# A change to a kernel

A Trainium2 kernel in raw Bass. Each change is traced through the code before it is run; then its result is given, and at the end why.

## The inputs

From the reference program:

~~~python
D_MODEL = 1024
BATCH = 1
SEQ = 256
DEPTH = 1
ATTN_HEAD_DIM = 64
ATTN_Q_HEADS = 16
ATTN_KV_HEADS = 2
ATTN_GROUP = ATTN_Q_HEADS // ATTN_KV_HEADS
ATTN_WIDTH = ATTN_Q_HEADS * ATTN_HEAD_DIM
ATTN_KV_WIDTH = ATTN_KV_HEADS * ATTN_HEAD_DIM
WINDOW = 128
ATTN_BLOCK = 128
HGRN_EXPAND = 128
HGRN_HEADS = D_MODEL // HGRN_EXPAND
HGRN_K = HGRN_EXPAND
HGRN_V = D_MODEL // HGRN_HEADS
HGRN_KEY_WIDTH = HGRN_HEADS * HGRN_K
HGRN_WIDTH = HGRN_HEADS * HGRN_V
CHUNK = 64
FFN_HIDDEN = -(-(8 * D_MODEL) // (3 * 256)) * 256
EPS = 1e-6
NEG_INF = -1e30
IN_SPLITS = (ATTN_WIDTH, ATTN_KV_WIDTH, ATTN_KV_WIDTH,
             HGRN_KEY_WIDTH, HGRN_KEY_WIDTH, HGRN_WIDTH, HGRN_WIDTH,
             D_MODEL, D_MODEL)
IN_WIDTH = sum(IN_SPLITS)
D_MIX = D_MODEL
SSD_WIDTH = D_MIX // 2
ATTN_WIDTH_2 = D_MIX - SSD_WIDTH
SSD_HEAD_DIM = 64
SSD_HEADS = SSD_WIDTH // SSD_HEAD_DIM
SSD_GROUPS = 2
SSD_HPG = SSD_HEADS // SSD_GROUPS
SSD_STATE = 128
SSD_CONV = 4
SSD_CHUNK = CHUNK
def setup_inputs(seed=0):
    out = dict(first_inputs(seed))
    for name, value in second_inputs(seed + 1).items():
        if name != "x":
            out[name + "_2"] = value
    return out
def setup_inputs(seed=0):
    import zlib
    import numpy as np
    out = dict(_drawn_inputs(seed))
    spreads = {}
    factors = {'b_in': 5.032,
     'attn_sinks': 8.0,
     'hgrn_lb_logits': 8.0,
     'hgrn_norm_g': 3.268,
     'norm_mix_w_2': 2.731,
     'ssd_conv_b_2': 8.0,
     'ssd_norm_w_2': 3.632,
     'norm_ffn_w_2': 3.052,
     'd_skip_2': 21.665}
    for name, (base, spread) in spreads.items():
        noise = np.random.default_rng([zlib.crc32(name.encode()), seed]).standard_normal(out[name].shape)
        drawn = base * np.exp(spread * noise) if base else spread * noise
        out[name] = __import__('jax').numpy.asarray(drawn.astype(out[name].dtype))
    for name, factor in factors.items():
        out[name] = (out[name] * factor).astype(out[name].dtype)
    return out
~~~

## The kernel

This version passes the check below. Parts that the changes do not touch are left out, as marked.

~~~python
import itertools
from contextlib import ExitStack
import concourse.bass as bass
from concourse import mybir
F32 = mybir.dt.float32
F32R = mybir.dt.float32r
BF16 = mybir.dt.bfloat16
U32 = mybir.dt.uint32
ACT = mybir.ActivationFunctionType
ALU = mybir.AluOpType
AX_X = mybir.AxisListType.X
P = 128
D = 1024
KD = D // P
T = 256
TB = T // P
DH = 64
C = 64
# ... lines 19 to 21 left out
NEG = -1e30
NRAW, NHL = 4, 3
AHEAD = NHL - 1
KP = 4
W = 512
# ... lines 27 to 36 left out
def tm_tiles(off, width, bank=2):
    return [("tm", bank + j, off, width, j) for j in range(TB)]
def group(weights, segments, tiles, evac, operand, kblocks=KD, kbase=0):
    head = kblocks % KP
    parts = [(0, head)] * (head > 0) + [(k, KP) for k in range(head, kblocks, KP)]
    return dict(w=weights, seg=segments, tiles=tiles, evac=evac, act=operand, parts=parts, kbase=kbase)
GROUPS = {}
# ... lines 44 to 55 left out
for _i in range(NF):
    GROUPS[f"f{_i}"] = group(("w_ffn_gate", "w_ffn_up"), [(_i * 256, 256), (_i * 256, 256)], cm_tiles(), "AADD", "P1")
# ... lines 58 to 64 stand in the diff
WITH_ADA = [(_n, 0) for _n in ("ga0", "hq0", "hq1", "hf1")]
# ... lines 66 to 71 left out
GATE_OF = {1: 0, 3: 1}
# ... lines 73 to 79 left out
def timeline():
# ... lines 81 to 84 left out
    def gemm(name, *after, only=None):
        parts = len(GROUPS[name]["parts"])
        for i in range(parts) if only is None else (only,):
            tl.append(("panel", name, i))
            tl.extend(later)
            later.clear()
            if (name, i) in WITH_ADA:
                tl.append(("ada", next(ada)))
            if i == parts - 1:
                tl.extend(before_evac.get(name, []))
                tl.append(("evac", name))
                if name.rstrip("0123456789") in ("f", "u", "xs", "bc", "hf"):
                    later.append(("tail", name))
            if i < len(after):
                tl.extend(after[i])
    def X(u):
        return [("pv", u - 1)] * (u > 0) + [("scores", u)] * (u < NU1)
    def Y(u):
        return [("pt", u)]
    gemm("q0")
    gemm("q1", [("vectors",)], [("setup",)])
    gemm("kv", [], X(0))
    gemm("ga0", Y(0), X(1))
# ... lines 108 to 120 stand in the diff
    gemm("bh0", [("hE", 1), ("hsplit", 1)], only=0)
    gemm("bh1", only=0)
    gemm("bh0", [], [("merge", 0)], only=1)
# ... lines 124 to 146 left out
def build(nc, IN, out):
    TL = timeline()
    panels = [(e[1], e[2]) for e in TL if e[0] == "panel"]
# ... lines 150 to 158 left out
    for i, (kind, q) in enumerate(stream):
        slot_loads[i % NRAW] += 16 * (i >= AHEAD) * (len(GROUPS[panels[q][0]]["seg"]) if kind == "w" else 1)
        landed.append(slot_loads[i % NRAW])
    with ExitStack() as ctx:
        on = Signals()
        on.a_exp = ctx.enter_context(nc.semaphore("a_exp"))
        on.abc_psum = ctx.enter_context(nc.semaphore("abc_psum"))
        on.ada_done = ctx.enter_context(nc.semaphore("ada_done"))
        on.ada_psum = ctx.enter_context(nc.semaphore("ada_psum"))
        on.adt = ctx.enter_context(nc.semaphore("adt"))
        on.bm_psum = ctx.enter_context(nc.semaphore("bm_psum"))
        on.cb = ctx.enter_context(nc.semaphore("cb"))
        on.cb_psum = ctx.enter_context(nc.semaphore("cb_psum"))
        on.consts = ctx.enter_context(nc.semaphore("consts"))
        on.conv0 = ctx.enter_context(nc.semaphore("conv0"))
        on.conv_done = ctx.enter_context(nc.semaphore("conv_done"))
        on.dsink = ctx.enter_context(nc.semaphore("dsink"))
        on.dt_abs = ctx.enter_context(nc.semaphore("dt_abs"))
        on.dt_e = ctx.enter_context(nc.semaphore("dt_e"))
# ... lines 178 to 183 stand in the diff
        on.evac_act = ctx.enter_context(nc.semaphore("evac_act"))
        on.evac_dve = ctx.enter_context(nc.semaphore("evac_dve"))
        on.ext_done = ctx.enter_context(nc.semaphore("ext_done"))
        on.ext_out = ctx.enter_context(nc.semaphore("ext_out"))
        on.g_done = ctx.enter_context(nc.semaphore("g_done"))
        on.hE1 = ctx.enter_context(nc.semaphore("hE1"))
        on.hE2 = ctx.enter_context(nc.semaphore("hE2"))
        on.hE3 = ctx.enter_context(nc.semaphore("hE3"))
        on.hE4 = ctx.enter_context(nc.semaphore("hE4"))
        on.hE5 = ctx.enter_context(nc.semaphore("hE5"))
        on.hKk = ctx.enter_context(nc.semaphore("hKk"))
        on.hKp = ctx.enter_context(nc.semaphore("hKp"))
        on.hQp = ctx.enter_context(nc.semaphore("hQp"))
        on.hQq = ctx.enter_context(nc.semaphore("hQq"))
        on.hS = ctx.enter_context(nc.semaphore("hS"))
        on.h_final = ctx.enter_context(nc.semaphore("h_final"))
        on.hat = ctx.enter_context(nc.semaphore("hat"))
        on.hat_psum = ctx.enter_context(nc.semaphore("hat_psum"))
        on.hb_done = ctx.enter_context(nc.semaphore("hb_done"))
        on.hdl = ctx.enter_context(nc.semaphore("hdl"))
        on.hdm = ctx.enter_context(nc.semaphore("hdm"))
        on.hf_log = ctx.enter_context(nc.semaphore("hf_log"))
        on.hfin = ctx.enter_context(nc.semaphore("hfin"))
        on.hk_done = ctx.enter_context(nc.semaphore("hk_done"))
        on.hkt = ctx.enter_context(nc.semaphore("hkt"))
        on.hkt_psum = ctx.enter_context(nc.semaphore("hkt_psum"))
        on.hkv_psum = ctx.enter_context(nc.semaphore("hkv_psum"))
        on.hq_done = ctx.enter_context(nc.semaphore("hq_done"))
        on.hs_done = ctx.enter_context(nc.semaphore("hs_done"))
        on.hsh = ctx.enter_context(nc.semaphore("hsh"))
        on.in_R2 = ctx.enter_context(nc.semaphore("in_R2"))
        on.in_brow = ctx.enter_context(nc.semaphore("in_brow"))
        on.in_dtw = ctx.enter_context(nc.semaphore("in_dtw"))
        on.in_par = ctx.enter_context(nc.semaphore("in_par"))
        on.in_rel = ctx.enter_context(nc.semaphore("in_rel"))
        on.in_x = [ctx.enter_context(nc.semaphore(f"in_x{b}")) for b in range(4)]
        on.lb_diff = ctx.enter_context(nc.semaphore("lb_diff"))
        on.lb_sig = ctx.enter_context(nc.semaphore("lb_sig"))
        on.c_silu = ctx.enter_context(nc.semaphore("c_silu"))
        on.merged = ctx.enter_context(nc.semaphore("merged"))
        on.mh = ctx.enter_context(nc.semaphore("mh"))
        on.mixed = ctx.enter_context(nc.semaphore("mixed"))
        on.negmax = ctx.enter_context(nc.semaphore("negmax"))
        on.o_bcast = ctx.enter_context(nc.semaphore("o_bcast"))
        on.o_psum = ctx.enter_context(nc.semaphore("o_psum"))
        on.o_sq = ctx.enter_context(nc.semaphore("o_sq"))
        on.out_left = ctx.enter_context(nc.semaphore("out_left"))
        on.out_right = ctx.enter_context(nc.semaphore("out_right"))
        on.panel_done = ctx.enter_context(nc.semaphore("panel_done"))
        on.pool_step = ctx.enter_context(nc.semaphore("pool_step"))
        on.probs = ctx.enter_context(nc.semaphore("probs"))
        on.pt_done = ctx.enter_context(nc.semaphore("pt_done"))
        on.pt_psum = ctx.enter_context(nc.semaphore("pt_psum"))
        on.pv_psum = ctx.enter_context(nc.semaphore("pv_psum"))
        on.rt_done = ctx.enter_context(nc.semaphore("rt_done"))
        on.rd_done = ctx.enter_context(nc.semaphore("rd_done"))
        on.scores_done = ctx.enter_context(nc.semaphore("scores_done"))
        on.seg = ctx.enter_context(nc.semaphore("seg"))
        on.seg_exp = ctx.enter_context(nc.semaphore("seg_exp"))
        on.sig_part = ctx.enter_context(nc.semaphore("sig_part"))
        on.snh = ctx.enter_context(nc.semaphore("snh"))
        on.snorm_done = ctx.enter_context(nc.semaphore("snorm_done"))
        on.hat_zero = ctx.enter_context(nc.semaphore("hat_zero"))
        on.sq_done = ctx.enter_context(nc.semaphore("sq_done"))
        on.stored = ctx.enter_context(nc.semaphore("stored"))
        on.sy = ctx.enter_context(nc.semaphore("sy"))
        on.sy_psum = ctx.enter_context(nc.semaphore("sy_psum"))
        on.tile_done = ctx.enter_context(nc.semaphore("tile_done"))
        on.tmp_done = ctx.enter_context(nc.semaphore("tmp_done"))
        on.u_ready = ctx.enter_context(nc.semaphore("u_ready"))
# ... lines 254 to 256 left out
        on.uh_done = ctx.enter_context(nc.semaphore("uh_done"))
# ... lines 258 to 281 left out
        on.ysq_done = ctx.enter_context(nc.semaphore("ysq_done"))
        on.y_done = ctx.enter_context(nc.semaphore("y_done"))
        on.rb_copy = ctx.enter_context(nc.semaphore("rb_copy"))
        on.aks = ctx.enter_context(nc.semaphore("aks"))
        on.pn = ctx.enter_context(nc.semaphore("pn"))
        on.o_gain = ctx.enter_context(nc.semaphore("o_gain"))
        on.o_ln = ctx.enter_context(nc.semaphore("o_ln"))
        on.o_r = ctx.enter_context(nc.semaphore("o_r"))
# ... lines 290 to 304 left out
        on.raw = [ctx.enter_context(nc.semaphore(f"raw{i}")) for i in range(NRAW)]
        TILE, USED, EV = {}, {}, {}
# ... lines 307 to 328 left out
        def sb(name, shape, dt=F32):
            return ctx.enter_context(nc.sbuf_tensor(name, shape, dt))
# ... lines 331 to 341 left out
        pyH = at("pyH", 0, [P, KD, T], F32R)
        pyL = at("pyL", 8, [P, KD, T], F32R)
        zH = at("zH", 0, [P, KF, T], F32R)
        zL = at("zL", 22, [P, KF, T], F32R)
        def scr(kb, *dims):
            n = 1
            for d in dims:
                n *= d
            v = arena[:, int((16 + kb) * 256):int((16 + kb) * 256) + n]
            if len(dims) == 1:
                return v
            names = "abc"[:len(dims)]
            return v.rearrange(f"p ({' '.join(names)}) -> p {' '.join(names)}", **dict(zip(names[1:], dims[1:])))
# ... lines 355 to 361 stand in the diff
        hQ, hK, hB, T1, T2 = scr(38, 4, T), scr(42, 4, T), scr(46, 4, T), scr(50, 4, T), scr(54, 4, T)
        hV, hG = scr(58, TB, 512), scr(62, 4, T)
        YF = scr(66, 4, T), T1
# ... lines 365 to 371 stand in the diff
        gfin, gout = scr(64, D), scr(40, D)
        HG, OUT = scr(52, TB, D), scr(44, TB, D)
# ... lines 374 to 382 stand in the diff
        dtrow = scr(58, T)[0:8]
        XS, YS, S2, pre = sb("XS", [P, 2, TB]), sb("YS", [P, 2, TB]), sb("S2", [P, TB]), sb("pre", [P, TB])
        fetch, fetch2 = sb("fetch", [P, 32]), sb("fetch2", [P, 1])
        acc0, acc1 = sb("acc0", [P, W]), sb("acc1", [P, W])
        brow = sb("brow", [P, D])
        GATE = ((acc0[:], acc1[:]), (brow[:, 0:W], brow[:, W:D]))
        ACC = [acc0[:], acc1[:]] + [scr(28 + 2 * i, W) for i in range(8)] + [brow[:, 0:W], brow[:, W:D]]
# ... lines 390 to 393 left out
        RM, NM, DS, ES, SU, RD = (sb(n, [P, 2, 8]) for n in ("RM", "NM", "DS", "ES", "SU", "RD"))
# ... lines 395 to 399 left out
        ps = ctx.enter_context(nc.psum_tensor("ps", [P, 8, 512], F32))
# ... lines 401 to 425 left out
        def half(i):
            return slice(i * W, (i + 1) * W)
# ... lines 428 to 430 left out
            return pc(("norm_mix_g", "norm_ffn_g")[n], k) if n < 2 else (am if n == 2 else af)[:, k:k + 1]
# ... lines 432 to 437 stand in the diff
        @block.sync
        def _(sp):
            for b in range(4):
                i, j = b // 2, b % 2
                sp.dma_start(res[:, j, half(i)], IN["x"][0, j * P:(j + 1) * P, half(i)]).then_inc(on.in_x[b], 16)
# ... lines 443 to 450 left out
            for i, (kind, q) in enumerate(stream):
# ... lines 452 to 478 left out
                if i == 10:
                    sp.wait_ge(on.ext_done, 1)
                    sp.dma_start(ext_dram[:, :], ext).then_inc(on.ext_out, 16)
                if kind == "w" and panels[q] == ("f1", 0):
                    sp.wait_ge(*EV["hi1", 1])
# ... lines 484 to 500 stand in the diff
            steps = [0]
            def step(ins):
                steps[0] += 1
                ins.then_inc(on.pool_step, 1)
                pool.wait_ge(on.pool_step, steps[0])
            def select(t, cond, fill, op=ALU.is_ge):
                base_, mult, stp = cond
                step(pool.affine_select(out=t, in_=t, compare_op=op, fill=fill, base=base_,
                                        pattern=[[stp, t.shape[-1]]], channel_multiplier=mult))
# ... lines 510 to 513 left out
            step(pool.memset(ones[:], 1.0))
            step(pool.memset(identb[:], 0.0))
            select(identb[:], (0, 1, -1), 1.0, ALU.not_equal)
# ... lines 517 to 528 stand in the diff
            step(pool.memset(CL[0:C, C:P], 0.0))
            step(pool.memset(SL[:], 1.0))
            select(SL[:], (-1, 1, -1), 0.0)
# ... lines 532 to 555 left out
        def _(act):
            columns = itertools.count()
            def table(f):
                c = next(columns)
                nc.scalar.activation(fetch[:, c:c + 1], eps[:], f)
# ... lines 561 to 571 left out
            def later_hi(n, k):
                q = AHEAD + next(PIDX[p] for p in LATER if LATER[p] == n)
                i = SIDX["w", q]
                if k == 0:
                    act.wait_ge(on.raw[i % NRAW], landed[i])
                    act.wait_ge(*USED[q - NHL])
                nc.scalar.activation(wH[:, q % NHL, k:k + 1, :], raw[:, i % NRAW, k:k + 1, :],
                                     ACT.Copy).then_inc(on.later_hi if k < KP - 1 else on.w_hi, 1)
            def square(n, i, j):
# ... lines 581 to 590 left out
                nc.scalar.activation(sqj, res[:, j, half(i)], ACT.Square,
                                     accum_out=XS[:, i, j:j + 1]).then_inc(on.sq_done, 1)
                if n == 2:
                    act.wait_ge(on.y_done, 2 * i + j + 1)
                    act.wait_ge(on.sq_done, 4 * n + 2 * i + j + 1)
                    nc.scalar.activation(sqj, Y[:, j, half(i)], ACT.Square,
                                         accum_out=YS[:, i, j:j + 1]).then_inc(on.ysq_done, 1)
            def root(n, j):
# ... lines 599 to 601 left out
                else:
# ... lines 603 to 617 stand in the diff
                    for j in range(TB):
# ... lines 619 to 638 stand in the diff
                    else:
                        nc.scalar.activation(p1H[:, k], TMP[:, k], ACT.Identity,
                                             bias=shift(n, k)).then_inc(on.uh_done, 1)
# ... lines 642 to 644 left out
            def evac(name):
                g = name.rstrip("0123456789")
                i = int(name[len(g):] or 0)
                def each(dst, f, **kw):
                    for m, t in enumerate(GROUPS[name]["tiles"]):
                        if GROUPS[name]["evac"][m] == "A":
                            act.wait_ge(on.tile_done, TILE[name, m])
                            bias = {a: b(m) if callable(b) else b for a, b in kw.items()}
                            nc.scalar.activation(dst(m), ps[:, t[1], 0:T], f, **bias).then_inc(on.evac_act, 1)
# ... lines 654 to 690 left out
                elif g in ("xs", "bc"):
# ... lines 692 to 694 left out
                    each(lambda m: XR[:, m, 3:T + 3], ACT.Copy)
                    act.wait_ge(on.evac_act, EV[name, 3][1])
                    s = int(g == "bc")
# ... lines 698 to 708 stand in the diff
                        act.wait_ge(on.uconv_done, 8 * i)
                    each(lambda m: UR[:, m, 2:T + 2], ACT.Copy)
                    act.wait_ge(on.evac_act, EV[name, 3][1])
# ... lines 712 to 736 left out
            for e in TL:
# ... lines 738 to 758 left out
                elif k == "setup":
                    act.wait_ge(on.in_dtw, 16)
                    nc.scalar.activation(dtH[:], dtw, ACT.Copy).then_inc(on.dtw_hi, 1)
                elif k == "scores":
                    u = e[1]
                    kind, n, h0, nh, nk = UNITS[u]
# ... lines 765 to 775 stand in the diff
                        nc.scalar.activation(ES[:, u % 2, 0:nh], DS[:, u % 2, 0:nh], ACT.Exp).then_inc(on.esink, 1)
                elif k == "pt":
                    u = e[1]
                    act.wait_ge(on.pt_psum, u + 1)
# ... lines 780 to 782 left out
                    nc.scalar.activation(PT[:, 4:8], pt67[:, 512:1024].rearrange("p (a b) -> p a b", b=P), ACT.Copy).then_inc(on.pt_done, 1)
                elif k == "pv":
                    u = e[1]
# ... lines 786 to 792 stand in the diff
                        act.wait_ge(on.hdm, s + 1)
                        nc.scalar.activation(T2, T1, ACT.Exp).then_inc(on.hE1, 1)
                    elif e[2] == 1:
                        act.wait_ge(on.hE1, s + 1)
                        nc.scalar.activation(T1, T1, ACT.Exp, scale=-1.0).then_inc(on.hE2, 1)
# ... lines 798 to 856 left out
                elif k == "ysum":
                    table(ACT.Ln)
                    act.wait_ge(on.yss, 1)
                    nc.scalar.activation(sT[:, 0], ysum, ACT.Ln, scale=1.0 / 512, bias=eps[:, 0:1]).then_inc(on.yln, 1)
                    act.wait_ge(on.yln, 1)
                    nc.scalar.activation(sT[:, 0], sT[:, 0], ACT.Exp, scale=-0.5).then_inc(on.yrt, 1)
                elif k == "snorm":
                    for t in range(4):
# ... lines 865 to 875 stand in the diff
            steps = [0]
            def step(ins):
                steps[0] += 1
                ins.then_inc(on.dve_step, 1)
                dve.wait_ge(on.dve_step, steps[0])
            def tt(o, a, b, op):
                return v.tensor_tensor(o, a, b, op)
            def stt(o, a, s, b, op0, op1):
                return v.scalar_tensor_tensor(out=o, in0=a, scalar=s, in1=b, op0=op0, op1=op1)
            def split_lo(q):
                i = SIDX["w", q]
                nk = GROUPS[panels[q][0]]["parts"][panels[q][1]][1]
# ... lines 888 to 966 left out
            def evac(name):
# ... lines 968 to 1027 left out
                elif g == "f":
                    dve.wait_ge(on.z_ready, i)
                    for m in range(2):
# ... lines 1031 to 1040 stand in the diff
                        for m in range(4):
                            dve.wait_ge(on.conv0, 4 * s + m + 1)
                            dve.wait_ge(on.conv_done, 12 * s + max(4 * (tap - 2) + m + 1, 0))
                            stt(XC[:, 4 * s + m], XR[:, m, tap:tap + T], pc("conv_w", 8 * tap + 4 * s + m),
                                XC[:, 4 * s + m], ALU.mult, ALU.add).then_inc(on.conv_done, 1)
# ... lines 1046 to 1072 left out
            for e in TL:
# ... lines 1074 to 1085 left out
                    evac(e[1])
# ... lines 1087 to 1097 stand in the diff
                    v.tensor_scalar(negb[:], pc("b_in", 18, 8), -1.0, None, ALU.mult)
                    dve.wait_ge(on.in_rel, 16)
                    step(v.memset(ext[:, 0:P - 1], 0.0))
                    v.tensor_scalar(ext[:, 0:P - 1], ext[:, 0:P - 1], ext[:, P - 1:P], None, ALU.add).then_inc(on.ext_done, 1)
                    dve.wait_ge(on.dtw_hi, 1)
                    tt(dtL[:], dtw, dtH[:].bitcast(F32), ALU.subtract).then_inc(on.dtw_lo, 1)
                elif k == "ada":
# ... lines 1105 to 1112 left out
                    for kk in range(KP):
# ... lines 1114 to 1116 left out
                        else:
                            ins = stt(to, raw[:, i % NRAW, kk], c, to, ALU.mult, ALU.add)
# ... lines 1119 to 1124 left out
                elif k == "scores":
                    u = e[1]
                    kind, n, h0, nh, nk = UNITS[u]
                    pu = u % 2
# ... lines 1129 to 1135 stand in the diff
                        step(stt(two(RM), two(RM), 0.125, sinks, ALU.mult, ALU.max))
                    v.tensor_scalar(NM[:, pu, 0:nh], RM[:, pu, 0:nh], -1.0, None, ALU.mult).then_inc(on.negmax, 1)
                    dve.wait_ge(on.negmax, u + 1)
                    if kind == 1:
                        tt(two(DS), two(NM), sinks, ALU.add).then_inc(on.dsink, 1)
                        dve.wait_ge(on.dsink, u + 1)
                    dve.wait_ge(on.probs, u + 1)
                    if kind == 1:
# ... lines 1144 to 1164 stand in the diff
                    elif e[2] == 1:
                        if s == 0:
                            dve.wait_ge(on.scores_done, NU1)
# ... lines 1168 to 1170 left out
                        tt(hKp, hK, T1, ALU.mult).then_inc(on.hKp, 1)
                    elif e[2] == 2:
                        dve.wait_ge(on.hKp, s + 1)
                        tt(f(T1), bc[:, :, C - 1:C].broadcast_to([P, 16, C]), bc, ALU.subtract).then_inc(on.hdl, 1)
                    else:
                        dve.wait_ge(on.hE4, s + 1)
                        tt(hK, hK, T1, ALU.mult).then_inc(on.hKk, 1)
                elif k == "hA":
                    s = e[1]
                    dve.wait_ge(on.hat_zero, s + 1)
                    dve.wait_ge(on.hat_psum, s + 1)
                    for c in range(2):
                        r = slice(C * c, C * c + C)
                        v.copy_predicated(hAT[r, :, r], hmask[r, :].unsqueeze(1).broadcast_to([C, 8, C]),
                                              ps[r, 4, :].rearrange("p (a b) -> p a b", b=C)).then_inc(on.hat, 1)
                elif k == "hB":
# ... lines 1187 to 1197 stand in the diff
                                      ALU.add)
                            ins.then_inc(on.hS, 1)
# ... lines 1200 to 1285 left out
                elif k == "snorm":
                    dve.wait_ge(on.yz, 4)
                    dve.wait_ge(on.yrt, 1)
                    def low(t):
                        dve.wait_ge(on.snh, t + 1)
                        tt(pyL[:, t], sY[:, t], pyH[:, t].bitcast(F32), ALU.subtract).then_inc(on.snorm_done, 1)
                    for t in range(4):
                        stt(sY[:, t], sY[:, t], pc("ssd_norm_w", t), sT[:, 0], ALU.mult, ALU.mult).then_inc(on.ytmp, 1)
                        if t >= 2:
# ... lines 1295 to 1300 stand in the diff
                    v.memset(UR[:, :, 0:2], 0.0).then_inc(on.ur_zero, 1)
        @block.tensor
        def _(pe):
            mm = nc.tensor.matmul
            def tr(o, i):
                return nc.tensor.transpose(o, i, ident[:])
# ... lines 1307 to 1323 left out
            def gate_sum(g):
# ... lines 1325 to 1332 stand in the diff
                for x in range(count):
# ... lines 1334 to 1338 left out
            def panel(name, part):
                q = PIDX[name, part]
                g = GROUPS[name]
                k0, nk = g["parts"][part]
# ... lines 1343 to 1402 left out
            for e in TL:
# ... lines 1404 to 1406 left out
                elif k == "norm":
                    n = e[1]
                    if n == 4:
                        continue
# ... lines 1411 to 1424 stand in the diff
                    last.then_inc(on.rb_psum, 1)
# ... lines 1426 to 1432 left out
                    ada_sum(e[1])
# ... lines 1434 to 1440 stand in the diff
                        pe.wait_ge(*EV["q1", 3])
                        pe.wait_ge(on.aks, 2)
                        pe.wait_ge(*EV["kv", 0])
# ... lines 1444 to 1450 stand in the diff
                        for hh in (a, a + 1):
# ... lines 1452 to 1460 stand in the diff
                            o = sc45[:, slot(nh, hh) * nk * P:(slot(nh, hh) + 1) * nk * P]
                            if kind == 1:
# ... lines 1463 to 1469 stand in the diff
                    pe.wait_ge(on.pn, u + 1)
                    if u:
                        pe.wait_ge(on.yT_done, u)
                        pe.wait_ge(on.pt_done, u)
                    if u == NU1:
# ... lines 1475 to 1481 stand in the diff
                    kind, n, h0, nh, nk = UNITS[u]
                    pe.wait_ge(on.pt_done, u + 1)
                    if kind == 1:
# ... lines 1485 to 1487 left out
                    for pair in range(nh // 2):
                        for kb in range(nk):
                            for x in range(2):
                                hh = 2 * pair + x
# ... lines 1492 to 1496 left out
                elif k == "hA":
# ... lines 1498 to 1512 left out
                    for j in range(TB):
                        for h in range(4):
                            last = tr(ps[:, 5 + j, h * P:(h + 1) * P], hK[:, h, j * P:(j + 1) * P])
                    last.then_inc(on.hkt_psum, 1)
                elif k == "hB":
# ... lines 1518 to 1529 stand in the diff
                    pe.wait_ge(on.hat, 2 * s + 2)
                    pe.wait_ge(on.hS, 9 * s + 9)
                    pe.wait_ge(on.hQq, s + 1)
                    for j in range(TB):
                        for h in range(4):
                            o = ps[:, 4 + 3 * j, h * P:(h + 1) * P]
                            cs = slice(h * P, h * P + P)
# ... lines 1537 to 1644 left out
~~~

## The check

Each version is built for the chip and then run in the instruction-level simulator with its race detector on. The run must end, and the outputs must be finite and agree with the reference within bounds. A version can fail by a data race, a semaphore race, a deadlock, NaN or inf, wrong values, a read of memory that it has not written, or a refusal by the build. The simulator fills memory that was never written with NaN and refuses most reads of bytes that still belong to an earlier tile.

## Change 1, to the kernel above

~~~diff
--- before.py
+++ after.py
@@ -58,7 +58,7 @@
     GROUPS[f"u{_i}"] = group("w_up_2", [(_i * 256, 256), (FF + _i * 256, 256)], cm_tiles(_i % 2 * 4), "AAAA", "P1")
 for _name, _c in (("z", 0), ("xs", 512), ("bc", 1024), ("q2", 1544), ("k2", 2056)):
     GROUPS[_name] = group("w_in_2", [(_c, W)], cm_tiles(), "AAAA", "P1")
-GROUPS["v2"] = group("w_in_2", [(2568, W)], tm_tiles(0, W), "DD", "P1")
+GROUPS["v2"] = group("w_in_2", [(2568, W)], tm_tiles(0, W), "AA", "P1")
 UNITS = [(1, 0, 0, 8, 1), (1, 0, 8, 8, 1), (1, 1, 0, 4, 2), (1, 1, 4, 4, 2), (1, 1, 8, 4, 2), (1, 1, 12, 4, 2),
          (2, 0, 0, 8, 1), (2, 1, 0, 4, 2), (2, 1, 4, 4, 2)]
 NU1 = 6
@@ -108,13 +108,13 @@
     gemm("ga1", Y(1), X(2))
     gemm("hq0", Y(2), X(3))
     gemm("hf0", Y(3), X(4))
-    gemm("hi0", Y(4), X(5) + [("hprep", 0, 0)])
+    gemm("hi0", Y(4) + [("hdm", 0)], X(5) + [("hprep", 0, 0)])
     gemm("hg0", Y(5) + [("hprep", 0, 1)], X(6) + [("hprep", 0, 2)])
     gemm("gb0", [("hprep", 0, 3)], [("hA", 0)])
     gemm("gb1", [("hB", 0)], [("hC", 0)])
     gemm("hq1", [("hD", 0)], [("hE", 0)])
     gemm("hf1")
-    gemm("hi1", [("hprep", 1, 0)], [("hprep", 1, 1)])
+    gemm("hi1", [("hdm", 1), ("hprep", 1, 0)], [("hprep", 1, 1)])
     gemm("hg1", [("hprep", 1, 2)], [("hprep", 1, 3)])
     gemm("ba0", [("hA", 1)], [("hB", 1)])
     gemm("ba1", [("hC", 1)], [("hsplit", 0), ("hD", 1)])
@@ -178,6 +178,8 @@
         on.dt_ln = ctx.enter_context(nc.semaphore("dt_ln"))
         on.dt_psum = ctx.enter_context(nc.semaphore("dt_psum"))
         on.dtw_hi = ctx.enter_context(nc.semaphore("dtw_hi"))
+        on.bias_done = ctx.enter_context(nc.semaphore("bias_done"))
+        on.biased = ctx.enter_context(nc.semaphore("biased"))
         on.dtw_lo = ctx.enter_context(nc.semaphore("dtw_lo"))
         on.dve_step = ctx.enter_context(nc.semaphore("dve_step"))
         on.esink = ctx.enter_context(nc.semaphore("esink"))
@@ -355,7 +357,8 @@
         vrow, dtw, ext = scr(10, P), scr(10.5, KD, 8), scr(40, 384)[0:8]
         Y, TMP = scr(52, TB, D), scr(44, KD, T)
         aQ, aK, aKS, aV = scr(0, KD, T), scr(8, T), scr(66, T), scr(9, TB, P)
-        PR, PT = scr(12, 8, P), scr(16, 8, P)
+        PT = scr(16, 8, P)
+        PR = [scr(8, 8, P) if u == 7 else scr(12, 8, P) for u in range(9)]
         SQ = scr(50, 4, T), scr(0, 4, T)
         hQp, hKp, hAT, hKT, hS = scr(0, 4, T), scr(4, 4, T), scr(8, 8, P), scr(12, TB, 512), scr(16, 3, 512)
         GA, GB = scr(22, KD, T), scr(30, KD, T)
@@ -365,7 +368,7 @@
         XC, XR = scr(0, 8, T), scr(8, 4, T + 3)
         SG, CB, XD = scr(22, 4, 384), scr(28, 384), scr(30, TB, 512)
         sY, sZ, sT = scr(34, 4, T), scr(38, 4, T), scr(42, 4, T)
-        q2, k2, v2, R2 = scr(46, 4, T), scr(50, 4, T), scr(58, TB, 512), scr(62, 8, T)
+        q2, k2, v2, relb = scr(46, 4, T), scr(50, 4, T), scr(58, TB, 512), scr(62, 8, T)
         TG, ZT = scr(60, 2, T), scr(62, 2, T)
         UR, UC = scr(30, 4, T + 2), scr(36, 4, T)
         sqj, gt = scr(60, W), scr(62, W)
@@ -374,9 +377,9 @@
         par = sb("par", [P, NPAR])
         ident, ones = sb("ident", [P, P]), sb("ones", [P, P])
         identb = sb("identb", [P, P], BF16)
-        mask1, mask2 = sb("mask1", [P, 256], BF16), sb("mask2", [P, P], BF16)
+        mask1 = sb("mask1", [P, 256], BF16)
         hmask = sb("hmask", [P, C], U32)
-        CL, M0, M1, SL, OL, J = (sb(n, [P, P]) for n in ("CL", "M0", "M1", "SL", "OL", "J"))
+        CL, M0, M1, SL, OL = (sb(n, [P, P]) for n in ("CL", "M0", "M1", "SL", "OL"))
         UT = sb("UT", [P, P], BF16)
         reset = sb("reset", [P, T], BF16)
         R0, R1, Ra, Rb = (sb(n, [P, TB]) for n in ("R0", "R1", "Ra", "Rb"))
@@ -432,6 +435,8 @@
         def shift(n, k):
             o = (0 if n == 2 else 24) + k
             return mod[:, o:o + 1]
+        def turned(t):
+            return t.rearrange("p (n q) -> p n q", q=P)[:, :, ::-1]
         def wide(c):
             return slice(c * T, (c + 1) * T)
         block = ctx.enter_context(nc.Block())
@@ -484,17 +489,17 @@
                     sp.dma_start(brow[:], IN["gate_bias"][:, D:2 * D]).then_inc(on.in_bias, 16)
                     sp.wait_ge(on.hs_done, 4)
                     sp.dma_start(gfin, IN["norm_final_g"][0:1, :].partition_broadcast(P)).then_inc(on.in_gain, 16)
-                if kind == "w" and panels[q] == ("u1", 0):
+                if kind == "w" and panels[q] == ("u4", 0):
                     sp.wait_ge(on.u_ready, 32)
                     sp.dma_start(gout, IN["final_norm_w"][0:1, :].partition_broadcast(P)).then_inc(on.in_gain, 16)
-                if kind == "w" and panels[q] == ("bc", 1):
+                if kind == "w" and panels[q] == ("q2", 0):
                     sp.wait_ge(on.ext_out, 16)
                     sp.wait_ge(on.u_ready, 24)
-                    sp.dma_start(R2, bass.AP(ext_dram.tensor, 0, [[1, P], [384, 8], [1, T]])).then_inc(on.in_R2, 16)
-            for j in range(TB):
-                for i, ready in enumerate((on.out_left, on.out_right)):
-                    sp.wait_ge(ready, j + 1)
-                    sp.dma_start(out[0, j * P:(j + 1) * P, half(i)], OUT[:, j, half(i)]).then_inc(on.stored, 16)
+                    sp.dma_start(relb, bass.AP(ext_dram.tensor, 0, [[1, P], [384, 8], [1, T]])).then_inc(on.in_R2, 16)
+            for j, i, ready in ((0, 0, (on.out_left, 1)), (0, 1, (on.out_left, 2)), (1, 1, (on.out_right, 1)),
+                                (1, 0, (on.out_left, 3))):
+                sp.wait_ge(*ready)
+                sp.dma_start(out[0, j * P:(j + 1) * P, half(i)], OUT[:, j, half(i)]).then_inc(on.stored, 16)
             sp.wait_ge(on.stored, 32 * TB)
         @block.gpsimd
         def _(pool):
@@ -517,12 +522,8 @@
             step(pool.memset(mask1[:], 0.0))
             select(mask1[:, 0:P], (-1, -1, 1), NEG)
             select(mask1[:, P:2 * P], (0, 1, -1), NEG)
-            step(pool.memset(mask2[:], 0.0))
-            step(pool.memset(mask2[0:C, C:P], NEG))
             step(pool.memset(reset[:], 1.0))
             step(pool.memset(reset[:, 0:T:C], 0.0))
-            step(pool.memset(J[:], 0.0))
-            select(J[:], (-(P - 1), 1, 1), 1.0, ALU.not_equal)
             step(pool.memset(UT[:], 1.0))
             select(UT[:], (0, -1, 1), 0.0)
             step(pool.tensor_copy(CL[:], UT[:]))
@@ -603,15 +604,28 @@
                     act.wait_ge(on.sq_done, 4 * n + 3 + j)
                 nc.scalar.activation(R0[:, j:j + 1], S2[:, j:j + 1] if n == 2 else XS[:, 1, j:j + 1], ACT.Sqrt,
                                      scale=1.0 / D, bias=pre[:, j:j + 1]).then_inc(on.rt_done, 1)
+            def gate(g, i):
+                act.wait_ge(on.gate_psum, 2 * g + i + 1)
+                nc.scalar.activation(GATE[g][i], ps[:, 2 * g + i, :], ACT.Copy).then_inc(on.gate_done, 1)
+            def store(j):
+                for i in range(2 - j):
+                    act.wait_ge(on.rd_done, 8 + j + 1)
+                    act.wait_ge(on.hg_done, 2 * i + j + 1)
+                    nc.scalar.activation(OUT[:, j, half(i)], HG[:, j, half(i)], ACT.Copy,
+                                         scale=R1[:, j:j + 1]).then_inc(on.out_left, 1)
             def norm(n):
                 table(ACT.Sqrt)
                 if n == 0:
                     for j in range(TB):
                         square(0, 0, j)
                 for j in range(TB):
+                    if j and n in GATE_OF:
+                        gate(GATE_OF[n], 0)
                     square(n, 1, j)
                     if n != 2:
                         root(n, j)
+                    if j == 0 and n == 4:
+                        store(0)
                 if n == 4:
                     return
                 if n == 2:
@@ -619,20 +633,19 @@
                         root(n, j)
                 if n == 0:
                     first_hi(0, 0, 1)
+                if n in GATE_OF:
+                    gate(GATE_OF[n], 1)
                 act.wait_ge(on.rb_psum, n + 1)
                 nc.scalar.activation(rbs, rb, ACT.Copy).then_inc(on.rb_copy, 1)
-                if n in GATE_OF:
-                    g = GATE_OF[n]
-                    act.wait_ge(on.gate_psum, g + 1)
-                    for i in range(2):
-                        nc.scalar.activation(GATE[g][i], ps[:, 2 * g + i, :], ACT.Copy).then_inc(on.gate_done, 1)
                 for k in range(KD):
                     if n == 0 and 0 < k < 4:
                         first_hi(0, k, 1)
                     elif n == 0 and k in (4, 5):
                         first_hi(1, 2 * k - 8, 2)
-                    elif n and k < KP:
-                        later_hi(n, k)
+                    elif n and 0 < k <= KP:
+                        later_hi(n, k - 1)
+                    if n == 1 and k == KD - 1:
+                        table(ACT.Silu)
                     act.wait_ge(on.tmp_done, 8 * n + k + 1)
                     if n < 2:
                         nc.scalar.activation(p1H[:, k], TMP[:, k], ACT.Copy).then_inc(on.uh_done, 1)
@@ -698,11 +711,15 @@
                     for m in range(4):
                         nc.scalar.activation(XC[:, 4 * s + m], XR[:, m, 0:T], ACT.Identity, scale=pc("conv_w", 4 * s + m), bias=pc("conv_b", 4 * s + m)).then_inc(on.conv0, 1)
                 elif name == "q2":
-                    each(lambda m: q2[:, m], ACT.Copy, scale=0.125)
+                    each(lambda m: turned(q2[:, m]), ACT.Copy, scale=0.125)
                 elif name == "k2":
                     each(lambda m: k2[:, m], ACT.Copy)
                 elif name == "z":
                     each(lambda m: sZ[:, m], ACT.Silu)
+                elif name == "v2":
+                    for j in range(TB):
+                        act.wait_ge(on.tile_done, TILE[name, j])
+                        nc.scalar.activation(v2[:, j], ps[:, 2 + j, :], ACT.Copy).then_inc(on.evac_act, 1)
                 elif g == "u":
                     act.wait_ge(on.ur_zero, 1)
                     if i:
@@ -765,11 +782,14 @@
                     table(ACT.Exp)
                     act.wait_ge(on.negmax, u + 1)
                     act.wait_ge(on.scores_done, u + 1)
-                    if u:
+                    if u and kind == 1:
                         act.wait_ge(on.pt_psum, u)
                     scale = 0.125 if kind == 1 else 1.0
                     for h in range(nh):
-                        ins = nc.scalar.activation(PR[:, h * nk:(h + 1) * nk, :], sc45[:, h * nk * P:(h + 1) * nk * P].rearrange("p (a b) -> p a b", b=P), ACT.Exp, scale=scale, bias=NM[:, u % 2, h:h + 1], accum_out=SU[:, u % 2, h:h + 1])
+                        p = PR[u][:, h * nk:(h + 1) * nk, :]
+                        s = sc45[:, h * nk * P:(h + 1) * nk * P].rearrange("p (a b) -> p a b", b=P)
+                        ins = nc.scalar.activation(p, s if kind == 1 else p, ACT.Exp, scale=scale,
+                                                   bias=NM[:, u % 2, h:h + 1], accum_out=SU[:, u % 2, h:h + 1])
                     ins.then_inc(on.probs, 1)
                     if kind == 1:
                         act.wait_ge(on.dsink, u + 1)
@@ -786,7 +806,9 @@
                     kind, n, h0, nh, nk = UNITS[u]
                     b0, nb = h0 // 2 + (4 if kind == 2 else 0), nh // 2
                     act.wait_ge(on.pv_psum, u + 1)
-                    nc.scalar.activation(pyH[:, b0:b0 + nb, n * P:(n + 1) * P], ps[:, 6, 0:nb * P].rearrange("p (a b) -> p a b", b=P), ACT.Copy).then_inc(on.yTh, 1)
+                    y = ps[:, 6, 0:nb * P].rearrange("p (a b) -> p a b", b=P)
+                    nc.scalar.activation(pyH[:, b0:b0 + nb, n * P:(n + 1) * P], y if kind == 1 else y[:, :, ::-1],
+                                         ACT.Copy).then_inc(on.yTh, 1)
                 elif k == "hprep":
                     s = e[1]
                     if e[2] == 0:
@@ -865,11 +887,7 @@
                         act.wait_ge(on.ytmp, t + 1)
                         nc.scalar.activation(pyH[:, t], sY[:, t], ACT.Copy).then_inc(on.snh, 1)
                 elif k == "store":
-                    for j in range(TB):
-                        act.wait_ge(on.rd_done, 8 + j + 1)
-                        act.wait_ge(on.hg_done, j + 1)
-                        nc.scalar.activation(OUT[:, j, half(0)], HG[:, j, half(0)], ACT.Copy,
-                                             scale=R1[:, j:j + 1]).then_inc(on.out_left, 1)
+                    store(1)
         @block.vector
         def _(dve):
             v = nc.vector
@@ -1031,10 +1049,6 @@
                         dve.wait_ge(on.tile_done, TILE[name, 2 + m])
                         dve.wait_ge(on.evac_act, EV[name, m][1])
                         tt(ZT[:, m], ps[:, 2 + m, 0:T], TG[:, m], ALU.mult).then_inc(on.evac_dve, 1)
-                elif name == "v2":
-                    for j in range(TB):
-                        dve.wait_ge(on.tile_done, TILE[name, j])
-                        v.tensor_copy(v2[:, j], ps[:, 2 + j, :]).then_inc(on.evac_dve, 1)
                 elif g in ("xs", "bc"):
                     s = int(g == "bc")
                     for tap in range(1, 4):
@@ -1087,11 +1101,10 @@
                 elif k == "tail":
                     tail(e[1])
                 elif k == "store":
-                    for j in range(TB):
-                        dve.wait_ge(on.rd_done, 8 + j + 1)
-                        dve.wait_ge(on.hg_done, 3 + j)
-                        v.tensor_scalar(OUT[:, j, half(1)], HG[:, j, half(1)], R1[:, j:j + 1], None,
-                                        ALU.mult).then_inc(on.out_right, 1)
+                    dve.wait_ge(on.rd_done, 10)
+                    dve.wait_ge(on.hg_done, 4)
+                    v.tensor_scalar(OUT[:, 1, half(1)], HG[:, 1, half(1)], R1[:, 1:2], None,
+                                    ALU.mult).then_inc(on.out_right, 1)
                 elif k == "setup":
                     dve.wait_ge(on.a_exp, 1)
                     step(v.tensor_scalar(nega[:], nega[:], -1.0, None, ALU.mult))
@@ -1129,7 +1142,17 @@
                     dve.wait_ge(on.scores_done, u + 1)
                     if u > 1:
                         dve.wait_ge(on.probs, u - 1)
-                    step(v.reduce_max(RM[:, pu, 0:nh], sc45[:, 0:nh * nk * P].rearrange("p (h k) -> p h k", h=nh), AX_X))
+                    s = sc45[:, 0:nh * nk * P]
+                    if kind == 2:
+                        dve.wait_ge(on.pt_psum, 6 + u // 8)
+                        dve.wait_ge(on.bias_done, 1)
+                        f = lambda t: t.rearrange("p (b a k) -> p b a k", b=2, a=nh // 2)
+                        s = PR[u].rearrange("p h n -> p (h n)")
+                        tt(f(s), f(sc45[:, 0:nh * nk * P]),
+                           relb[:, h0:h0 + nh, (2 - nk) * P:2 * P].rearrange("p (a b) k -> p b a k", b=2),
+                           ALU.add).then_inc(on.biased, 1)
+                        dve.wait_ge(on.biased, u - 5)
+                    step(v.reduce_max(RM[:, pu, 0:nh], s.rearrange("p (h k) -> p h k", h=nh), AX_X))
                     if kind == 1:
                         sinks = pc("sinks", h0, nh).rearrange("p (a b) -> p b a", b=2)
                         two = lambda t: t[:, pu, 0:nh].rearrange("p (b a) -> p b a", b=2)
@@ -1144,21 +1167,21 @@
                         dve.wait_ge(on.esink, u + 1)
                         step(tt(SU[:, u % 2, 0:nh], SU[:, u % 2, 0:nh], ES[:, u % 2, 0:nh], ALU.add))
                     step(v.reciprocal(RD[:, u % 2, 0:nh], SU[:, u % 2, 0:nh]))
-                    p = PR.rearrange("p (h b) n -> p h (b n)", h=nh)
+                    p = PR[u].rearrange("p (h b) n -> p h (b n)", h=nh)
                     tt(p, p, RD[:, u % 2, 0:nh].unsqueeze(2).broadcast_to([P, nh, nk * P]), ALU.mult).then_inc(on.pn, 1)
                 elif k == "pv":
                     u = e[1]
                     kind, n, h0, nh, nk = UNITS[u]
                     b0, nb = h0 // 2 + (4 if kind == 2 else 0), nh // 2
                     dve.wait_ge(on.yTh, u + 1)
-                    tt(pyL[:, b0:b0 + nb, n * P:(n + 1) * P],
-                           ps[:, 6, 0:nb * P].rearrange("p (a b) -> p a b", b=P),
-                           pyH[:, b0:b0 + nb, n * P:(n + 1) * P].bitcast(F32), ALU.subtract).then_inc(on.yT_done, 1)
-                elif k == "hprep":
+                    y = ps[:, 6, 0:nb * P].rearrange("p (a b) -> p a b", b=P)
+                    tt(pyL[:, b0:b0 + nb, n * P:(n + 1) * P], y if kind == 1 else y[:, :, ::-1],
+                       pyH[:, b0:b0 + nb, n * P:(n + 1) * P].bitcast(F32), ALU.subtract).then_inc(on.yT_done, 1)
+                elif k in ("hdm", "hprep"):
                     s = e[1]
                     bc = hB.rearrange("p h n -> p (h n)").rearrange("p (c n) -> p c n", n=C)
                     f = lambda t: t.rearrange("p h n -> p (h n)").rearrange("p (c n) -> p c n", n=C)
-                    if e[2] == 0:
+                    if k == "hdm":
                         dve.wait_ge(on.hb_done, 4 * s + 4)
                         dve.wait_ge(on.hk_done, 4 * s + 4)
                         tt(f(T1), bc, bc[:, :, C // 2 - 1:C // 2].broadcast_to([P, 16, C]), ALU.subtract).then_inc(on.hdm, 1)
@@ -1187,11 +1210,11 @@
                     s = e[1]
                     bank = (7, 5, 6)
                     dve.wait_ge(on.hE5, s + 1)
-                    dve.wait_ge(on.hkv_psum, 3 * s + 1)
+                    dve.wait_ge(on.hkv_psum, 2 * s + 1)
                     v.tensor_copy(hS[:, 0], ps[:, 7, :]).then_inc(on.hS, 1)
                     dve.wait_ge(on.hS, 9 * s + 1)
                     for c in (1, 2):
-                        dve.wait_ge(on.hkv_psum, 3 * s + c + 1)
+                        dve.wait_ge(on.hkv_psum, 2 * s + c)
                         for h in range(4):
                             cs = slice(h * P, h * P + P)
                             ins = stt(hS[:, c, cs], hS[:, c - 1, cs], E5[:, h, c:c + 1], ps[:, bank[c], cs], ALU.mult,
@@ -1295,6 +1318,8 @@
                             low(t - 2)
                     low(2)
                     low(3)
+                    dve.wait_ge(on.in_R2, 16)
+                    v.memset(relb[C:P, :, P + C:2 * P], NEG).then_inc(on.bias_done, 1)
                 if k == "norm" and e[1] == 2:
                     v.memset(XR[:, :, 0:3], 0.0).then_inc(on.xr_zero, 1)
                 if k == "norm" and e[1] == 3:
@@ -1325,8 +1350,7 @@
                 pe.wait_ge(on.w_lo, SIDX["ada", (3, 23)[g]] + 1)
                 pe.wait_ge(*EV[("out0", "oo0")[g], 1])
                 for i in range(2):
-                    last = mm(ps[:, 2 * g + i, :], ones[:], ACC[10 * g + i], start=True, stop=True)
-                last.then_inc(on.gate_psum, 1)
+                    mm(ps[:, 2 * g + i, :], ones[:], ACC[10 * g + i], start=True, stop=True).then_inc(on.gate_psum, 1)
             def ada_sum(where):
                 a, count = SUM_AT[where]
                 pe.wait_ge(on.ada_done, a - 2)
@@ -1411,14 +1435,14 @@
                     for j in range(TB if n == 0 else 0):
                         stream_in(0, 0, j)
                         turn(0, range(4), (j,))
+                    if n in GATE_OF:
+                        gate_sum(GATE_OF[n])
                     if n:
                         stream_in(n, 0, 0)
                         stream_in(n, 0, 1)
                         turn(n, range(4), range(TB))
                     if n == 2:
                         ada_sum("norm")
-                    if n in GATE_OF:
-                        gate_sum(GATE_OF[n])
                     for j in range(TB):
                         pe.wait_ge(on.rd_done, 2 * n + j + 1)
                         last = spread(rb[:, j * P:(j + 1) * P], R1[:, j:j + 1])
@@ -1434,7 +1458,9 @@
                 elif k == "scores" and e[1] < 8 or k == "scores_mm":
                     u = e[1]
                     kind, n, h0, nh, nk = UNITS[u]
-                    if u:
+                    if u > NU1:
+                        pe.wait_ge(on.biased, u - NU1)
+                    elif u:
                         pe.wait_ge(on.probs, u)
                     if kind == 1:
                         pe.wait_ge(on.consts, 1)
@@ -1444,7 +1470,6 @@
                     else:
                         pe.wait_ge(*EV["q2", 3])
                         pe.wait_ge(*EV["k2", 3])
-                        pe.wait_ge(on.in_R2, 16)
                         pe.wait_ge(on.seg, 2)
                     ks = slice(0, nk * P) if n else slice(0, P)
                     for a in range(0, nh, 2):
@@ -1452,9 +1477,6 @@
                             o = sc45[:, slot(nh, hh) * nk * P:(slot(nh, hh) + 1) * nk * P]
                             if kind == 1:
                                 mm(o, identb[:], mask1[:, (2 - nk) * P:2 * P], start=True, stop=False)
-                            else:
-                                mm(o, J[:], R2[:, h0 + hh, (2 - nk) * P:2 * P], start=True, stop=False)
-                                mm(o[:, (nk - 1) * P:nk * P], identb[:], mask2[:], start=False, stop=False)
                         for hh in (a, a + 1):
                             h = h0 + hh
                             r = slice(C * (h % 2), C * (h % 2) + C)
@@ -1463,7 +1485,7 @@
                                 kk = aK if h // 8 == h % 2 else aKS
                                 last = mm(o, aQ[r, h // 2, n * P:(n + 1) * P], kk[r, ks], start=False, stop=True)
                             else:
-                                last = mm(o, q2[r, h // 2, n * P:(n + 1) * P], k2[r, h // 2, ks], start=False, stop=True)
+                                last = mm(o, q2[r, h // 2, n * P:(n + 1) * P], k2[r, h // 2, ks], start=True, stop=True)
                     last.then_inc(on.scores_done, 1)
                 elif k == "pt":
                     u = e[1]
@@ -1475,7 +1497,7 @@
                         pe.wait_ge(on.yln, 1)
                         pe.wait_ge(on.cb, 2)
                     for b in range(8):
-                        last = tr(pt67[:, b * P:(b + 1) * P], PR[:, b, :])
+                        last = tr(pt67[:, b * P:(b + 1) * P], PR[u][:, b, :])
                     last.then_inc(on.pt_psum, 1)
                 elif k == "pv":
                     u = e[1]
@@ -1518,12 +1540,13 @@
                     s = e[1]
                     pe.wait_ge(*EV[f"hi{s}", 1])
                     pe.wait_ge(on.hkt, 2 * s + 2)
-                    for c in range(3):
-                        r = slice(C * (c % 2), C * (c % 2) + C)
+                    for pair in ((0, 1), (2,)):
                         for h in range(4):
-                            cs = slice(h * P, h * P + P)
-                            last = mm(ps[:, (7, 5, 6)[c], cs], hKT[r, c // 2, cs], hV[r, c // 2, cs], start=True,
-                                      stop=True)
+                            for c in pair:
+                                r = slice(C * (c % 2), C * (c % 2) + C)
+                                cs = slice(h * P, h * P + P)
+                                last = mm(ps[:, (7, 5, 6)[c], cs], hKT[r, c // 2, cs], hV[r, c // 2, cs], start=True,
+                                          stop=True)
                         last.then_inc(on.hkv_psum, 1)
                 elif k == "hC":
                     s = e[1]
~~~

### Trace

1. The hunks in order.
 - `GROUPS["v2"]` evac "DD" becomes "AA".
 - Timeline: `("hdm", 0)` is added after Y(4) in hi0 and `("hdm", 1)` ahead of `("hprep", 1, 0)` in hi1. Both `("hprep", s, 0)` events stay.
 - Semaphores `bias_done` and `biased` are new.
 - `PR` becomes a list of nine views: scr(8) for u = 7, scr(12) otherwise. `R2` is renamed `relb`, still scr(62). `mask2` and `J` go.
 - `turned` gives a reversed view of each 128-column block.
 - SP: the gout load moves to u4 and the relb load to q2; output stores are reordered over `out_left` 1, 2, 3 and `out_right` 1.
 - Pool: the mask2 and J builds go.
 - ACT: `gate`, `store`, norm ordering, q2 evacuated reversed, v2 evacuated on ACT, exp in place in PR for kind 2, pv read back reversed.
 - DVE: v2 branch removed, store cut to one tile, kind 2 bias added into PR, pv reversed, the hprep dispatch changed, hkv_psum counts changed, memset of relb's corner.
 - PE: `gate_psum` per matmul, gate_sum earlier, scores without J/mask2, hkv matmuls paired.

2. v2 evacuation. ACT waits `TILE[name, j]` and copies bank 2 + j into `v2[:, j]`, incrementing `evac_act`. The group tag is "AA", so two increments match two tiles. The EV bookkeeping is in lines left out, but it is driven by the evac string as in `each`. The counts agree.

3. hkv_psum. PE increments after pair (0, 1) and after (2,), so two per s. DVE waits 2s+1 for c = 0. In the loop the wait is 2s+c: 2s+1 for c = 1 (bank 5, in the first pair) and 2s+2 for c = 2 (bank 6). For s = 1 these are 3, 3, 4. All are met by the matching increment.

4. gate_psum. For g = 0 PE gives 1 and 2; ACT waits 2g+i+1 = 1, 2. For g = 1 it gives 3, 4 and ACT waits 3, 4. In norm(1), `gate(0, 0)` stands before `square(n, 1, 1)`, and PE now issues gate_sum before `stream_in`. Does PE need that later square first? gate_sum's printed waits are w_lo and EV of out0/oo0, neither an output of that norm. No cycle in the printed lines.

5. Stores. `store(0)` runs i = 0, 1, giving out_left 1 and 2; `store(1)` runs i = 0 only, giving 3. SP waits 1, 2, out_right 1, then 3, for tiles (0,0), (0,1), (1,1), (1,0). Each pairs with its writer. ACT's hg_done waits are 1 and 3 for j = 0, the same positions the old waits (j+1 and 3+j) gave.

6. Kind 2 softmax. For u = 6, DVE waits scores_done 7, pt_psum 6 + 0 = 6 and bias_done 1, writes PR[6] and increments biased to 1, then waits u - 5 = 1. For u = 7, biased reaches 2; PR[7] lies at scr(8), 4 KiB ending at scr(12), apart from PR[6]. For u = 8, pt_psum 7 guards PR[8] against the transposes of PR[6], which share scr(12). PE's scores for u = 7 wait biased 1, after the only reader of sc45 for u = 6. ACT's exp waits negmax, which follows biased on DVE. The partial-range relb memset is on DVE after in_R2 16, and bias_done orders the reader. The reversal arithmetic needs q2 columns turned once and the result turned back on both pyH and pyL; both use `y[:, :, ::-1]`. This agrees.

7. The hdm/hprep dispatch on DVE. The branch is now `elif k in ("hdm", "hprep"):` with `if k == "hdm":` first. The printed continuation is `elif e[2] == 1:`, `elif e[2] == 2:`, then a bare `else:` holding `dve.wait_ge(on.hE4, s + 1)` and `tt(hK, hK, T1, ALU.mult).then_inc(on.hKk, 1)`. For `("hdm", 0)` the first test is true, so e[2] on a two-element tuple is never read. Where does `("hprep", 0, 0)` go?

8. It is still in the timeline: `X(5) + [("hprep", 0, 0)]`. On DVE, k is "hprep", so the first test is false; e[2] is 0, so neither 1 nor 2 matches; the `else` is taken. Before the change that event took `if e[2] == 0`, so the unchanged, left-out loop head did pass it through to this branch. The hunk ends exactly at old line 1164 and line 1165 is the printed `elif e[2] == 1:`, so no hidden test for 0 sits between.

9. Thus DVE, after hdm 0 and at hprep (0, 0), waits hE4 ≥ 1. Who raises hE4? ACT does, in lines 798 to 856, left out. ACT's printed part gives hE1 at part 0 (after hdm 1) and hE2 at part 1. hE4 guards the factor T1 that multiplies hK in part 3, and that T1 starts as the difference DVE writes in part 2 with `.then_inc(on.hdl, 1)`. An ACT instruction turning this T1 into the factor must follow hdl, since it reads what DVE wrote.

10. DVE's program reaches `hdl` only at `("hprep", 0, 2)`, after the blocked wait at `("hprep", 0, 0)` in the same in-order stream. hKp of part 1, which part 2 itself awaits, is behind it too. So hE4 needs hdl, hdl needs DVE to move on, and DVE needs hE4. The wait has no earlier source: s = 0 is the first half, and hE4 starts at 0.

11. Could the hidden ACT lines raise hE4 without hdl? Then DVE would multiply hK by an unrelated T1, and again at part 3, making hK wrong and hKk count twice. That would be a value fault, but it contradicts the dependency the earlier code needs on T1. The stop is far the likelier end.

12. Other engines after the stop. ACT passes hE1 and hE2 and then stalls. PE stalls at hA or sooner on DVE's products. No other engine increments hE4 in printed lines.

13. Weighing. The count changes in steps 2 to 6 close on printed waits. The one fault is certain on every schedule: a DVE `else` branch that now also catches part 0 and waits on a semaphore whose producer depends on later DVE work. The forecast is a deadlock, at the first `("hprep", 0, 0)`. The residual doubt is the left-out ACT lines that raise hE4.

Verdict before the run: it deadlocks (chance of passing: 4 in 100).

### Result

The version deadlocked.

~~~text
DeadlockException: Deadlock detected!
simulate(): machine quiescent with 9 timeline(s) still parked — deadlock:
  Core 0: DVE waits for ACT, ACT waits for DVE.
  Core 0: DVE is stuck at I-2087 (TensorTensor, kernel.py:900): hE4 (Sem130) is 0 and must be >= 1. ACT I-810 (Activation, kernel.py:826) would add 1, but comes 4 instructions after I-804, where ACT is stuck; 1 more instruction would add to it.
  Core 0: ACT is stuck at I-804 (Activation, kernel.py:822): hQp (Sem134) is 0 and must be >= 1. DVE I-2092 (TensorTensor, kernel.py:900) would add 1, but comes 3 instructions after I-2087, where DVE is stuck; 1 more instruction would add to it.
  Core 0: SP is stuck at I-118 (DMACopy, kernel.py:469): w_lo (Sem201) is 20 and must be >= 21. DVE I-2089 (TensorTensor, kernel.py:900) would add 1, but comes 1 instruction after I-2087, where DVE is stuck; 129 more instructions would add to it.
  Core 0: PL is stuck at I-497 (EventSemaphore, just before kernel.py:547): hE3 (Sem129) is 0 and must be >= 1. ACT I-804 (Activation, kernel.py:822) would add 1, but ACT is stuck at it; 1 more instruction would add to it.
  Core 0: PE is stuck at I-4634 (EventSemaphore, just before kernel.py:1377): w_lo (Sem201) is 20 and must be >= 21. DVE I-2089 (TensorTensor, kernel.py:900) would add 1, but comes 1 instruction after I-2087, where DVE is stuck; 129 more instructions would add t
~~~

## Trying a fix

Steps 8 to 10 found this: DVE is parked at I-2087 with hE4 at 0, and ACT, at I-804, needs hQp from DVE's later I-2092. The repair must confine the bare `else:` to part 3; ACT still needs the `("hprep", s, 0)` events. The message is cut.

~~~diff
--- before.py
+++ after.py
@@ -1196,5 +1196,5 @@
                         dve.wait_ge(on.hKp, s + 1)
                         tt(f(T1), bc[:, :, C - 1:C].broadcast_to([P, 16, C]), bc, ALU.subtract).then_inc(on.hdl, 1)
-                    else:
+                    elif e[2] == 3:
                         dve.wait_ge(on.hE4, s + 1)
                         tt(hK, hK, T1, ALU.mult).then_inc(on.hKk, 1)
~~~

With the test for part 3, DVE passes both `("hprep", s, 0)` events without an instruction, reaches parts 1 and 2, and hKk counts once for each s. ACT still runs part 0 after hdm. No count or space total changes. The main risk is a second fault further on: DVE's new wait on in_R2 inside snorm, or `store(0)` waiting for hg_done 3 before the second square, may stall, and their left-out neighbours cannot be checked. Chance of passing: 76 in 100.

The patched version passed the check.

The run confirms that both halves get past `("hprep", s, 0)` and that neither stall named in the forecast happens; the patched version was not run on a chip. The patch cures the fault, adds no wait and gives up nothing of the change. "No count or space total changes" is false of counts: in the failing version's code hKk would rise twice for each s, now once. Steps 8 to 10 found DVE's wait on hE4; ACT's wait on hQp comes from the message, not from those steps.

## Why change 1 failed

The rule that decides the case: a bare `else:` takes every event that the tests above it leave over, and in an in-order stream a wait must not depend on work that stands later in that stream. Before the change `if e[2] == 0:` caught part 0, so only part 3 reached the `else:`.

The rule comes from the code and the message. The Trainium skill's overview gives each engine its own instruction stream, synchronised only by semaphores, so the same cycle would hang a chip (not run).

The trace in hindsight. The forecast of a deadlock at the first `("hprep", 0, 0)` was right. Steps 7 and 8 decided it, and they hold. Steps 9 and 10 rested on left-out ACT lines and inferred a cycle through hdl; the message shows it closing sooner, at hQp, since ACT stops before the instruction that would raise hE4. Whether ACT also waits for hdl is not printed. The result settles step 11's doubt: ACT is the one engine the message names as raising hE4, and it stops short of doing so. The patched version's pass bears out that the counts of steps 2 to 6 hid no second failure in this check.

To carry over. When one case of an if/elif chain is moved to a new event name while the old event stays in the schedule, trace the old event through the chain and check that a bare `else` does not catch it and wait on a semaphore that depends on later work of the same engine.
